# A change to a kernel

A Trainium2 kernel in raw Bass. Each change is traced through the code before it is run; then its result is given, and at the end why.

## The inputs

From the reference program:

~~~python
D_MODEL = 1024
BATCH = 1
SEQ = 512
DEPTH = 1
CHUNK = 64
Q_BLOCK = 128
EPS = 1e-6
D_MIX = D_MODEL
M_HEADS = 4
M_WIDTH = D_MIX // 2
M_HEAD_DIM = M_WIDTH // M_HEADS
CONV_WIDTH = 4
A_HEADS = 4
A_WIDTH = D_MIX - M_WIDTH
A_HEAD_DIM = A_WIDTH // A_HEADS
A_QK_DIM = A_HEAD_DIM // 2
IN_SIZES = (2 * M_WIDTH, M_WIDTH, M_WIDTH, M_HEADS, M_HEADS, A_WIDTH, A_WIDTH, A_WIDTH)
IN_COLS = sum(IN_SIZES)
IN_SPLITS = tuple(int(s) for s in np.cumsum(IN_SIZES)[:-1])
N_GROUPS = 4
EXPERTS_PER_GROUP = 8
N_EXPERTS = N_GROUPS * EXPERTS_PER_GROUP
TOP_K = 2
D_EXPERT = D_MODEL // 2
MOE_BLOCK = 256
PLE_DIM = 256
MIX_WIDTH = D_MODEL
POOL_WIDTH = MIX_WIDTH // 2
POOL_WINDOWS = (2, 4, 8, 16)
N_POOL_GROUPS = len(POOL_WINDOWS)
POOL_GROUP = POOL_WIDTH // N_POOL_GROUPS
HEAD_DIM = 64
ATTN_WIDTH = MIX_WIDTH - POOL_WIDTH
N_Q_HEADS = ATTN_WIDTH // HEAD_DIM
N_KV_HEADS = 2
GQA_GROUP = N_Q_HEADS // N_KV_HEADS
KV_WIDTH = N_KV_HEADS * HEAD_DIM
WINDOW = 128
BLOCK = 128
def setup_inputs(seed=0):
    out = dict(first_inputs(seed))
    for name, value in second_inputs(seed + 1).items():
        if name != "x":
            out[name + "_2"] = value
    return out
def setup_inputs(seed=0):
    import zlib
    import numpy as np
    out = dict(_drawn_inputs(seed))
    spreads = {}
    factors = {'norm1_w': 2.843,
     'b_igate': 64.0,
     'conv_b': 4.494,
     'm_norm_w': 3.349,
     'q_norm_w': 5.755,
     'k_norm_w': 4.75,
     'lambda_q1': 5.272,
     'a_norm_w': 3.881,
     'norm2_w': 3.847,
     'b_group': 6.177,
     'b_expert': 4.472,
     'attn_sinks_2': 200.0,
     'ln1_b_2': 2.889,
     'ln2_b_2': 3.154,
     'b_ple_gate_2': 8.0}
    for name, (base, spread) in spreads.items():
        noise = np.random.default_rng([zlib.crc32(name.encode()), seed]).standard_normal(out[name].shape)
        drawn = base * np.exp(spread * noise) if base else spread * noise
        out[name] = __import__('jax').numpy.asarray(drawn.astype(out[name].dtype))
    for name, factor in factors.items():
        out[name] = (out[name] * factor).astype(out[name].dtype)
    return out
~~~

## The kernel

This version passes the check below. Parts that the changes do not touch are left out, as marked.

~~~python
from contextlib import ExitStack
import numpy as np
import concourse.bass as bass
from concourse import mybir
F32 = mybir.dt.float32
BF16 = mybir.dt.bfloat16
F32R = mybir.dt.float32r
I32 = mybir.dt.int32
ALU = mybir.AluOpType
ACT = mybir.ActivationFunctionType
AX = mybir.AxisListType.X
P = 128
T = 512
D = 1024
TT = T // P
DT = D // P
# ... lines 17 to 30 left out
PER_EXPERT_MAX = -(-T // BLK)
BLOCKS_MAX = 2 * T // BLK + NE
BLOCKS_HELD = BLOCKS_MAX + PER_EXPERT_MAX + 2
NO_ROW = 2 * T
# ... lines 35 to 38 left out
FFT = 4 * D // P
# ... lines 40 to 68 left out
def build(nc, A, out):
# ... lines 70 to 74 left out
    with ctx:
        base = -(-nc.sbuf_base // 32) * 32
        ring = sb("ring", [P, RING, UNIT])
        X = sb("X", [P, TT, D])
        HT = sb("HT", [P, DT, T])
        M = sb("M", [P, 17920])
        def as_r(name, a, *shape):
            return nc.alloc_sbuf_tensor_at(name, [P] + list(shape), F32R, offset=base + 4 * a)
        HT_AT = RING * UNIT + TT * D
        M_AT = HT_AT + DT * T
# ... lines 85 to 91 left out
        wrow = sb("wrow", [HEADS, T])
# ... lines 93 to 109 left out
        def m(a, *shape):
            v = M[:, a:a + int(np.prod(shape))]
            if len(shape) == 2:
                v = v.rearrange("p (a b) -> p a b", a=shape[0])
            if len(shape) == 3:
                v = v.rearrange("p (a b c) -> p a b c", a=shape[0], b=shape[1])
            return v
        MV, MO = m(0, TT, 512), m(2048, TT, 512)
        QA, KA, AV = m(4096, HEADS, T), m(6144, HEADS, T), m(8192, TT, 512)
        MIXA = m(10240, HEADS, T)
        JUNK3 = m(2048, D)
        JUNK2 = m(0, 2, D)
# ... lines 122 to 126 left out
        RI, RF, RT, RB, RR, RM, REM = (m(14336 + 512 * k, T)[0:HEADS] for k in range(7))
        GTOK = m(13312, TT, 8)
        LAMIN = m(13376, 4, QK)[0:1]
        LAMP = m(13632, 2 * QK)[0:1]
        IOS, ROWV = m(10112, BLK).bitcast(I32), m(10176, 2 * TT)
        POS1H, BLK1H, BLKV = m(10240, 2 * TT, BLK), m(10752, 2 * TT, BLOCKS_HELD), m(11264, 2 * TT, BLOCKS_HELD)
        ASKED, BEGUN = m(15488, 1)[0:1], m(15489, 1)[0:1]
        ROWF, HALF2 = m(15360, BLOCKS_HELD)[0:BLK], m(15424, BLOCKS_HELD)[0:BLK]
        QKM = X[:, :, :].rearrange("p t d -> p (t d)").rearrange("p (c t) -> p c t", c=8)
        HN, G3 = m(4096, TT, D), m(0, D)
        WR = m(8192, DT, NG + NE)
        BR = m(8480, NG + NE)
        SQS = (SQD, SQM)
        UPPER, ONESB = m(15872, P // 2).bitcast(BF16), m(15936, P // 2).bitcast(BF16)
        LG = m(8704, TT, NG + NE)
        OHG, D4, EXPG = m(8848, TT, NG), m(8864, TT, NG), m(8880, TT, NG)
        E8, C8, H8, OH1, OH2 = (m(8896 + 32 * k, TT, EG) for k in range(5))
        T32, O1, O2 = (m(9056 + 128 * k, TT, NG, EG) for k in range(3))
        OHS = m(9440, TT * NE // 2).bitcast(BF16).rearrange("p (t e) -> p t e", t=TT)
        NB, BEF, ROOM = m(9568, NE), m(9600, NE), m(8896 + 32, NE)
        TH = m(9632, NE * (PER_EXPERT_MAX - 1))
        IOG, IO8 = m(9856, TT * NG), m(9872, TT * EG)
        IOG4, IO88 = m(9856, TT, NG), m(9872, TT, EG)
        RS = m(9904, 8, TT)
        P2, DM = m(9936, TT), m(9940, TT)
        RANK = m(9952, TT + 1, NE)
        XG, GAIN2 = m(0, D)[0:BLK], m(8576, D)
        XTS = as_r("XTS", M_AT + 1536, DT, 2, BLK)
        YB = m(2560, 2, 512)[0:BLK]
        SG, HIDG = m(3584, FT, BLK), m(3840, FT, BLK)
        ids = m(15232, 2 * BLOCKS_HELD)[0:BLK].bitcast(I32).rearrange("p (n o) -> p n o", o=2)
        SUM2 = m(12800, 2 * BLK)
        HIDS = as_r("HIDS", M_AT + 14720, 2, FT, BLK)
        GUS = m(15872, 2, 512)
        HI = [as_r(f"hi{u}", a, UNIT) for u, a in enumerate((HT_AT, M_AT + UNIT, M_AT + 2 * UNIT))]
        YG = m(4096, 2, TT, D)
        BM = m(12288, W2_HEADS, 2 * P)
        DISTI, BANDM = BM[:, 0, :], BM[:, 1, :]
        BIAS0 = m(17408, 2 * P)
        Q2, K2, V2, U2, DP = m(0, PAIRS, T), m(2048, T), m(2560, TT, P), m(3072, 4, T), m(5120, 4, T)
        MIX2 = m(7168, DT, T)
        PW = m(11264, 2, T)
        SC2 = m(14336, 3, 2 * 2 * P).rearrange("p n (a k) -> p n a k", a=2)
        PT2 = m(15872, 2, 512)
        ATS = [as_r(f"ats{k}", M_AT + 8192 * k, FFT // 2, T) for k in range(2)]
        SQR = m(16384, 2, T)
        split_hi = [ring_r[k] for k in HI_SLOTS]
        HTS = [v[:, :].rearrange("p (k t) -> p k t", k=DT) for v in (ring_r[X_SLOT], HI[0])]
        LNB1, LNG1 = m(0, D), m(16384, D)
        WP2 = m(16896, 4, P)
        LNG2, LNB2, BG = (HT[:, 2 * k:2 * k + 2, :].rearrange("p a b -> p (a b)") for k in range(3))
# ... lines 178 to 184 stand in the diff
        results = nc.dram_tensor("results", [NO_ROW, D], F32, kind="Internal").ap()
        full = [sem(f"bank_full{b}") for b in range(8)]
        empty = [sem(f"bank_empty{b}") for b in range(8)]
        slot_in = [sem(f"slot_in{s}") for s in range(RING)]
        unit_used = sem("unit_used")
        x_in = [sem(f"x_in{t}") for t in range(TT)]
        small_in = sem("small_in")
        wgates_in = sem("wgates_in")
        sink_in = sem("sink_in")
        router_in = sem("router_in")
        gain2_in = sem("gain2_in")
        consts = sem("consts")
        sumsq = sem("sumsq")
        ms_ready = sem("ms_ready")
        root_done = sem("root_done")
        xn_ready = sem("xn_ready")
        dve_step = sem("dve_step")
        silu_done = sem("silu_done")
        row_dve = sem("row_dve")
        row_act = sem("row_act")
        rows_done = sem("rows_done")
        lam_prod = sem("lam_prod")
        nmax_ready = sem("nmax_ready")
        ad_ready = sem("ad_ready")
        w_ready = sem("w_ready")
        fin_d_sq = sem("fin_d_sq")
        fin_m_sq = sem("fin_m_sq")
        fin_in = sem("fin_in")
        fin_ready = sem("fin_ready")
        x_kept = sem("x_kept")
        hn_ready = sem("hn_ready")
        weighted = sem("weighted")
        h_out = sem("h_out")
        r_dve = sem("r_dve")
        r_act = sem("r_act")
        oh_ready = sem("oh_ready")
        tab_ready = sem("tab_ready")
        wts_ready = sem("wts_ready")
        slots_hot = sem("slots_hot")
        idx_kept = [sem(f"idx_kept{k}") for k in range(2)]
        waits_met = sem("waits_met")
        ids_ready = sem("ids_ready")
        rows_asked = sem("rows_asked")
        rows_in = sem("rows_in")
        xt_full = sem("xt_full")
        xt_hi = sem("xt_hi")
        xt_lo = sem("xt_lo")
        w_hi = sem("w_hi")
        w_lo = sem("w_lo")
        gate_raw_used = sem("gate_raw_used")
        up_raw_used = sem("up_raw_used")
# ... lines 236 to 272 left out
        ple_in = sem("ple_in")
        ple_out = [sem(f"ple_out{k}") for k in range(3)]
# ... lines 275 to 288 left out
        def filled(eng, key):
            eng.wait_ge(full[turn[key][0]], turn[key][1] + 1)
            return ps[:, turn[key][0], :]
        def leave(ins, key):
            ins.then_inc(empty[turn[key][0]], 1)
        def left(eng, key):
            eng.wait_ge(empty[turn[key][0]], turn[key][1] + 1)
# ... lines 296 to 346 left out
        def _(pe):
            def transposes(key, bank, src, n, width=P, idn=None):
                o = open_turn(pe, key, bank)
                idn = ident[:, :] if idn is None else idn
                for c in range(n):
                    ins = pe.transpose(o[:, c * width:(c + 1) * width], src[:, c * P:(c + 1) * P], idn)
                fill_turn(ins, key)
# ... lines 354 to 417 left out
            def normed_turn(k):
                left(pe, NORMED[k])
                transposes(("T",) + NORMED[k], 6 + k % 2, (ND, NM)[k % 2], HEADS)
# ... lines 421 to 424 left out
            def scores(n):
# ... lines 426 to 428 left out
                if kind == "d":
                    if h == 0:
                        left(pe, ("T", "aq", i))
                        left(pe, ("T", "ak", i))
# ... lines 433 to 464 left out
            def filler(n):
                q, half_ = divmod(n, 2)
                if q < len(FILL_1):
                    project(*FILL_1[q], FILL_1[q], False, (half_,), FILL_BANK)
                else:
                    t, c = divmod(q - len(FILL_1), 2)
# ... lines 471 to 485 left out
                    for t in range(TT):
                        left(pe, ("mv", t))
                if h == 0:
                    open_turn(pe, ("O", i, kind), O_BANKS[i % 2])
                o = ps[:, O_BANKS[i % 2], :]
                for j in range(i + 1):
                    ins = pe.matmul(o[:, h * P:(h + 1) * P], a[:, j * P:(j + 1) * P],
                                    v[:, j, h * P:(h + 1) * P], start=(j == 0), stop=(j == i))
                if h == HEADS - 1:
                    fill_turn(ins, ("O", i, kind))
            def final_d(i):
                left(pe, ("O", i, "d"))
                transposes(("F", i, "d"), AT_BANK, ND, HEADS)
            def final_m(i):
                pe.wait_ge(fin_ready, i + 1)
                transposes(("F", i, "m"), AT_BANK, NM, HEADS)
            for n in range(len(ITEMS) + 2):
                if n < len(ITEMS):
                    scores(n)
                    filler(n)
                if n == 1:
                    normed_turn(len(NORMED) - 1)
                if n >= 2:
                    outputs(n - 2)
                if 1 <= n <= len(ITEMS):
                    turned(n - 1)
                if 7 <= n < 23 and (n - 7) % 4 == 0:
                    final_d((n - 7) // 4)
                if 23 <= n < 35 and (n - 23) % 4 == 0:
                    final_m((n - 23) // 4)
            E = NG + NE
            def turn_h(t):
                for c in range(2):
                    pe.wait_ge(hn_ready, t + 1 + (c if t == TT - 1 else 0))
                    transposes(("h2", t, c), 2 + (2 * t + c) % 4, HN[:, t, c * 512:(c + 1) * 512], 4)
            def route(t):
                left(pe, ("h2", t, 0))
                left(pe, ("h2", t, 1))
                for k in range(DT):
                    ins = pe.matmul(ps[:, 7, t * E:(t + 1) * E], HT[:, k, t * P:(t + 1) * P], WR[:, k, :],
                                    start=(k == 0), stop=(k == DT - 1))
                return ins
            for c in range(2):
                out_piece(c, 2, 0, DT, c)
            final_m(TT - 1)
            turn_h(0)
            turn_h(1)
            out_piece(0, 3, 0, DT, 0)
            pe.wait_ge(router_in, 64)
            open_turn(pe, "route", 7)
            route(0)
            route(1)
# ... lines 538 to 543 stand in the diff
                c, t = divmod(n, TT)
                o = open_turn(pe, ("pl", n), n % 4)
                for k in range(2):
# ... lines 547 to 558 stand in the diff
            for t in range(TT + 1):
                for j in range(min(t + 1, TT)):
# ... lines 561 to 574 stand in the diff
                for k in range(DT):
                    ins = pe.transpose(ps[:, 6, k * BLK:(k + 1) * BLK], XG[:, k * P:(k + 1) * P], ident[0:BLK, 0:BLK])
                ins.then_inc(xt_full, 1)
            def expert_block(e, g, odd, last, ahead):
                raw = expert_slots(odd)
                def product(u, part):
                    until(pe, w_lo if part else w_hi, e * 7 + (2 * u + 3))
                    w = (ring_r[raw[u]] if part else HI[u])[:, :].rearrange("p (k c) -> p k c", k=DT)
                    for k in range(DT):
                        ins = pe.matmul(ps[:, u, :], XTS[:, k, :, :].rearrange("p s b -> p (s b)"), w[:, k, :],
                                        start=(part == 1 and k == 0), stop=(part == 0 and k == DT - 1))
                    return ins
                def summed(u):
                    until(pe, gu_out, g * 2 + (u + 1))
                    for f in range(FT):
                        bank = 7 if u == 1 and f >= 2 else 2 + u
                        ins = pe.matmul(ps[:, bank, f * BLK:(f + 1) * BLK], GUS[:, u, f * P:(f + 1) * P],
                                        SUM2[:, 0:BLK], start=True, stop=True)
                        if u == 1 and f == 1:
                            ins.then_inc(sum_full, 1)
                    ins.then_inc(sum_full, 1)
                until(pe, xt_lo, g + 1)
                product(0, 1).then_inc(gate_raw_used, 1)
                product(0, 0).then_inc(gate_full, 1)
                product(1, 1).then_inc(up_raw_used, 1)
                product(1, 0).then_inc(up_full, 1)
                summed(0)
                summed(1)
                turn_rows(g + 1)
                until(pe, y_left, g * 2 + 1)
                until(pe, w_lo, e * 7 + 7)
                w_rest = ring_r[raw[2]][:, :].rearrange("p (k c) -> p k c", k=FT)
                w_top = HI[2][:, :].rearrange("p (k c) -> p k c", k=FT)
                for pair in range(2):
                    until(pe, hid_hi, g * 2 + (pair + 1))
                    for c in range(2):
                        for f in (2 * pair, 2 * pair + 1):
                            ins = pe.matmul(ps[0:BLK, 4 + c, :], HIDS[:, 0, f, :], w_rest[:, f, c * 512:(c + 1) * 512],
                                            start=(f == 0), stop=False)
                ins.then_inc(down_raw_used, 1)
                until(pe, hid_ready, g + 1)
                for c in range(2):
                    for a in range(2):
                        for f in range(FT):
                            ins = pe.matmul(ps[0:BLK, 4 + c, :], HIDS[:, a, f, :], w_top[:, f, c * 512:(c + 1) * 512],
                                            start=False, stop=(a == 1 and f == FT - 1))
                    ins.then_inc(y_full, 1)
            pe.wait_ge(tab_ready, 1)
            pe.wait_ge(consts2, N_CONSTS2)
            turn_rows(0)
            each_expert(pe, expert_block)
            for t in range(TT):
# ... lines 627 to 651 left out
            def pooled(n):
                for q in range(POOL_STEP * n, min(POOL_STEP * (n + 1), 4 * DT)):
                    c, k = divmod(q, DT)
# ... lines 655 to 664 left out
            def scores2(n):
                i, j = divmod(n, PAIRS)
# ... lines 667 to 673 left out
            def turned2(n):
                i, j = divmod(n, PAIRS)
# ... lines 676 to 682 left out
            def outputs2(n):
                i, j = divmod(n, PAIRS)
# ... lines 685 to 805 left out
        def _(sp):
            W1, W2, RT_ = A["w_in"][0], A["w_in_2"][0], None
            cols_of = {"mq": C_MQ, "mk": C_MK, "mo": C_MO, "aq": C_AQ, "ak": C_AK, "av": C_AV, "mv": C_MV}
            def load(u):
# ... lines 810 to 812 left out
                def put(d, src):
                    sp.dma_start(d, src).then_inc(slot_in[s], 16)
# ... lines 815 to 818 left out
                elif u.startswith("out"):
                    put(k8, columns(A["w_out"][0], 512 * int(u[3]), 512))
                elif u == "q2":
                    for h in range(W2_HEADS):
                        c = P * (h % PAIRS) + QK * (h // PAIRS)
                        put(k8[:, :, c:c + QK], columns(W2, 512 + QK * h, QK))
                elif u == "kv2":
                    put(dst[:, 0:DT * 2 * P].rearrange("p (k c) -> p k c", k=DT), columns(W2, 1024, 256))
                elif u == "pool2":
                    put(k8, columns(W2, 0, 512))
                elif u.startswith("mix"):
                    w = A["w_out_2"][0][:, 512 * int(u[3]):512 * int(u[3]) + 512]
                    put(k8[:, 0:4, :], w[0:512].rearrange("(k p) c -> p k c", p=P))
                    for a in range(2):
                        rows_ = w[512 + 256 * a:768 + 256 * a].rearrange("(j d) c -> d j c", d=QK)
                        put(k8[a * QK:(a + 1) * QK, 4:8, :], rows_)
                elif u.startswith("up"):
                    put(k8, columns(A["w_ff1_2"][0], 512 * int(u[2:]), 512))
                elif u.startswith("down"):
                    n = int(u[4:])
                    put(dst.rearrange("p (k c) -> p k c", k=4),
                        A["w_ff2_2"][0][512 * n:512 * n + 512].rearrange("(k p) c -> p k c", p=P))
                else:
                    put(k8, columns(A["w_ple_gate_2"][0], 512 * int(u[4]), 512))
            def load_expert(e, odd):
                for s, w, k in zip(expert_slots(odd), ("w_gate", "w_up", "w_down"), (DT, DT, FT)):
                    src = A[w][0, bass.ds(e, 1)].rearrange("e (p k) c -> p (e k) c", p=P)
                    yield s, ring[:, s, :].rearrange("p (k c) -> p k c", k=k), src
            def small(dst, src, s=small_in):
                sp.dma_start(dst, src).then_inc(s, 16)
            def row(name, q):
                return A[name][0].rearrange("(q c) -> q c", q=q)
            small(PROWS[R_N1:R_N1 + 8], row("norm1_w", 8))
            small(PROWS[R_N2:R_N2 + 8], row("norm2_w", 8))
            small(PROWS[R_CB:R_CB + 8], row("conv_b", 8))
            small(PROWS[R_CW:R_CW + 32], A["conv_w"][0].rearrange("w (c p) -> (w c) p", p=P))
            small(PROWS[R_MN:R_MN + 1], A["m_norm_w"])
            small(PROWS[R_AN:R_AN + 1], A["a_norm_w"])
            small(PROWS[R_PS:R_PS + 4], row("pool_scale_2", 4))
            for c in range(2):
                small(PROWS[R_QN:R_QN + 1, c * QK:(c + 1) * QK], A["q_norm_w"])
                small(PROWS[R_KN:R_KN + 1, c * QK:(c + 1) * QK], A["k_norm_w"])
            small(wgates[:, :, :], A["w_in"][0][:, C_GATES:C_GATES + 8].rearrange("(k p) c -> p k c", p=P), wgates_in)
            for k, nm in enumerate(("lambda_q1", "lambda_k1", "lambda_q2", "lambda_k2")):
                small(LAMIN[:, k, :], A[nm])
            small(rg[:, 0:1], A["b_igate"].rearrange("o h -> h o"))
            small(rg[:, 1:2], A["b_fgate"].rearrange("o h -> h o"))
            sp.dma_start(sink[:, :], A["attn_sinks_2"].to_broadcast([P, W2_HEADS])).then_inc(sink_in, 16)
            for n, u in enumerate(UNITS_1):
                if n >= len(RAW_SLOTS):
                    used_up(sp, UNITS_1[n - len(RAW_SLOTS)])
                load(u)
            last_use = {1: "mv", 0: "mo", 2: "mo", 5: "mo", 3: "out0", 4: "out1"}
            first_loads = {s: (dst, src) for odd in range(2) for s, dst, src in load_expert(odd, odd)}
            for s, u in last_use.items():
# ... lines 874 to 879 stand in the diff
                sp.wait_ge((gate_raw_used, up_raw_used, down_raw_used)[k], end)
            with sp.Fori(1, NE // 2) as ii:
                for odd in range(2):
                    for k, (s, dst, src) in enumerate(load_expert(2 * ii + odd, odd)):
                        freed(2 * ii + (odd - 2), k)
                        sp.dma_start(dst, src).then_inc(slot_in[s], 16)
            for n, u in enumerate(UNITS_2):
                if n < RING:
                    if n == 3:
                        sp.wait_ge(yg_in[TT - 1], 32)
                    freed(NE - 2 + n // 3, n % 3)
                else:
                    used_up(sp, before_in_slot[u])
                load(u)
            for k in range(3):
                sp.wait_ge(ple_out[k], 16 * len(range(k, 2 * TT, 3)))
            for c in range(2):
                used_up(sp, ("down6", "down7")[c])
                sp.dma_start(OUT2[:, c, :, :], ple_rows.rearrange("(t p) c -> p t c", p=P)[:, :, c * 512:(c + 1) * 512]).then_inc(ple_back[c], 16)
            res = out[0].rearrange("(t p) c -> p t c", p=P)
            for n in range(2 * TT):
                c, t = divmod(n, TT)
                sp.wait_ge(out_ready, n + 1)
                sp.dma_start(res[:, t, c * 512:(c + 1) * 512], OUT2[:, c, t, :]).then_inc(stored, 16)
            sp.wait_ge(stored, 16 * 2 * TT)
        @block.gpsimd
        def _(pool):
            made = [0]
            def const(ins, wait=False):
                ins.then_inc(consts, 1)
                made[0] += 1
                if wait:
                    pool.wait_ge(consts, made[0])
            def select(t, pattern, base, mult, op, fill, wait=False):
                const(pool.affine_select(out=t, in_=t, pattern=pattern, base=base, channel_multiplier=mult,
                                         compare_op=op, fill=fill), wait)
            const(pool.memset(ident[:, :], 0.0))
            const(pool.memset(identb[:, :], 0.0))
            const(pool.memset(maskc[:, :], 0.0))
            const(pool.memset(headsel[:, :, :], 0.0))
            const(pool.memset(maskk[:, :], 0.0))
            const(pool.memset(ones[:, :], 1.0))
            const(pool.memset(half[:, :], -0.5))
            const(pool.memset(idx[:, 1, :], NO_ROW))
            const(pool.memset(tab[:, 0, 0:1], 0))
            const(pool.iota(inv16[:, :], [[1, 16]], base=1, channel_multiplier=0,
                            allow_small_or_imprecise_dtypes=True), True)
            select(ident[:, :], [[-1, P]], 0, 1, ALU.not_equal, 1.0)
            select(identb[:, :], [[-1, P]], 0, 1, ALU.not_equal, 1.0)
            select(maskc[:, :], [[-1, P]], 0, 1, ALU.is_ge, NEG)
            select(headsel[:, :, :], [[-1, HEADS], [0, P]], 0, 1, ALU.not_equal, 1.0)
# ... lines 931 to 978 left out
            def gather_rows():
                pool.indirect_dma_start(
                    out=XG, out_offset=None, in_=h_rows,
                    in_offset=bass.IndirectOffsetOnAxis(idx[:, 0, 0:1], 0),
                    bounds_check=T - 1, oob_is_err=False).then_inc(rows_in, 16)
# ... lines 984 to 1006 left out
            for n in range(TT, 2 * TT):
                left(pool, ("pl", n))
# ... lines 1009 to 1018 left out
            for g, w in enumerate(POOL_WINDOWS):
                left(pool, ("u2", g))
                src, k, sh = U2[:, g, :], 0, 1
                while sh < w:
                    dst = PW[:, k, :]
                    step(pool.tensor_copy(dst[:, 0:sh], src[:, 0:sh]), False)
                    step(pool.tensor_tensor(dst[:, sh:T], src[:, sh:T], src[:, 0:T - sh], ALU.add))
# ... lines 1026 to 1028 left out
                step(pool.tensor_scalar(dst[:, w:T], src[:, w:T], 1.0 / w, None, ALU.mult))
# ... lines 1030 to 1033 left out
        def _(act):
            xt = A["x"][0].rearrange("(t p) c -> p t c", p=P)
# ... lines 1036 to 1044 left out
            def unit_hi(units, j, before, s_hi):
# ... lines 1046 to 1049 left out
                act.activation(split_hi[j % 2][:, :], ring[:, s, :], ACT.Copy).then_inc(s_hi, 1)
            def hi_1(j, part):
                if part == 0:
# ... lines 1053 to 1056 left out
                c = slice(part * UNIT // 2, (part + 1) * UNIT // 2)
                act.activation(split_hi[j % 2][:, c], ring[:, place[SPLIT_1[j]][0], c], ACT.Copy).then_inc(w1_hi, 1)
            hi_1(0, 0)
            hi_1(0, 1)
            for t in range(TT):
# ... lines 1062 to 1065 left out
                act.activation(HTS[0][:, :, t * P:(t + 1) * P], HT[:, :, t * P:(t + 1) * P], ACT.Copy).then_inc(x1_hi, 1)
# ... lines 1067 to 1069 left out
            leave(act.activation(lamc[:, 0:2], ps[:, 7, 0:2], ACT.Exp), "lam")
# ... lines 1071 to 1076 left out
            act.activation(RT, RT, ACT.Exp).then_inc(row_act, 1)
# ... lines 1078 to 1081 left out
            act.activation(REM, RM, ACT.Exp, scale=-1.0).then_inc(row_act, 1)
# ... lines 1083 to 1095 left out
            def normed_out(k):
                u, n = NORMED[k]
                key = ("T", u, n)
                q = filled(act, key).rearrange("p (h t) -> p h t", h=HEADS)
                dst, gain = (QA, R_QN) if u == "aq" else (KA, R_KN)
                leave(act.activation(dst[:, :, n * P:(n + 1) * P], q, ACT.Copy, scale=prm[:, gain:gain + 1]), key)
# ... lines 1102 to 1109 left out
            def exps(n):
                i, h, kind = ITEMS[n]
                W = (i + 1) * P
                if kind == "d":
# ... lines 1114 to 1116 left out
                    for c in range(2):
                        leave(act.activation(EE[:, c, 0:W], filled(act, ("S", n, c))[:, 0:W], ACT.Exp,
                                       bias=st[:, 18 + 8 * (n % 2) + c:19 + 8 * (n % 2) + c], scale=QK ** -0.5,
                                       accum_out=st[:, 20 + 8 * (n % 2) + c:21 + 8 * (n % 2) + c]), ("S", n, c))
                else:
# ... lines 1122 to 1126 left out
                    leave(act.activation(DD[:, 0:W], p[:, 0:W], ACT.Exp, bias=cols[:, 0, i, h:h + 1]), ("S", n, 0))
            def filled_out(q):
                u, t = FILL_1[q]
                dst, func = {"av": (AV, ACT.Copy), "mv": (MV, ACT.Copy), "mo": (MO, ACT.Sigmoid)}[u]
                leave(act.activation(dst[:, t, :], filled(act, (u, t)), func), (u, t))
            def squared_d(i):
                act.activation(SQD, filled(act, ("O", i, "d")), ACT.Square).then_inc(fin_d_sq, 1)
            def squared_m(i):
                act.wait_ge(fin_in, i + 1)
                act.activation(SQM, NM, ACT.Square).then_inc(fin_m_sq, 1)
            def final_out(i, kind):
                dst, gain = (MIXA, R_AN) if kind == "d" else (HT, R_MN)
                key = ("F", i, kind)
                q = filled(act, key).rearrange("p (h t) -> p h t", h=HEADS)
                leave(act.activation(dst[:, 0:HEADS, i * P:(i + 1) * P], q, ACT.Copy, scale=prm[:, gain:gain + 1]), key)
            def square_x(t):
                if t:
                    act.wait_ge(sumsq, TT + 8 + t)
                act.activation(JUNK3, X[:, t, :], ACT.Square, accum_out=st[:, 4 + t:5 + t]).then_inc(sumsq, 1)
            for n in range(len(ITEMS) + 2):
                if n == N_D:
                    for t in range(TT):
                        act.dma_start(HN[:, t, :], xt[:, t, :]).then_inc(x_in[t], 16)
                if n < len(ITEMS):
                    exps(n)
                if n == 1:
                    normed_out(len(NORMED) - 1)
                if n in (0, 1):
                    hi_1(5, n)
                if n in (8, 9):
                    hi_1(6, n - 8)
                if n % 2 and n // 2 < len(FILL_1):
                    filled_out(n // 2)
                if 5 <= n < 21 and (n - 5) % 4 == 0:
                    squared_d((n - 5) // 4)
                if 21 <= n and (n - 21) % 4 == 0:
                    squared_m((n - 21) // 4)
                if 1 <= n <= N_D:
                    key, W = ("AT", n - 1), (ITEMS[n - 1][0] + 1) * P
                    leave(act.activation(ATD[:, 0:W], filled(act, key)[:, 0:W], ACT.Copy), key)
                if 7 <= n < 23 and (n - 7) % 4 == 0:
                    final_out((n - 7) // 4, "d")
                if 23 <= n and (n - 23) % 4 == 0:
                    final_out((n - 23) // 4, "m")
                if n == N_D + 4:
                    act.dma_start(GAIN2, A["norm2_w"].to_broadcast([P, D])).then_inc(gain2_in, 16)
                    small(WR[:, :, 0:NG], A["w_group"][0].rearrange("(p k) c -> p k c", p=P), router_in)
                    small(WR[:, :, NG:NG + NE], A["w_expert"][0].rearrange("(p k) c -> p k c", p=P), router_in)
                    small(BR[:, 0:NG], A["b_group"].to_broadcast([P, NG]), router_in)
                    small(BR[:, NG:NG + NE], A["b_expert"].to_broadcast([P, NE]), router_in)
                if n == len(ITEMS):
                    for t in range(2):
                        left(act, ("o", 0, t))
                        left(act, ("o", 1, t))
                        left(act, ("S", n - 1, 1))
                        act.activation(X[:, t, :], HN[:, t, :], ACT.Copy).then_inc(x_kept, 1)
                    for t in range(2):
# ... lines 1184 to 1189 stand in the diff
            left(act, ("o", 0, 2))
            left(act, ("o", 1, 2))
            square_x(2)
            store_rows(0)
            store_rows(1)
            act.wait_ge(sumsq, TT + 8 + TT - 1)
            for c in range(2):
                left(act, ("o", c, TT - 1))
                acc = (7, 82)[c]
                act.activation(JUNK3[:, c * 512:(c + 1) * 512], X[:, TT - 1, c * 512:(c + 1) * 512], ACT.Square,
# ... lines 1200 to 1226 stand in the diff
                if a == 0:
                    act.wait_ge(slot_in[s], raw_loads(e, odd, s))
                act.activation(HI[u][:, c], ring[:, s, c], ACT.Copy).then_inc(w_hi, 1)
            def rows_hi(g):
                act.wait_ge(xt_full, g + 1)
                act.activation(XTS[:, :, 0, :], ps[:, 6, :].rearrange("p (k b) -> p k b", k=DT), ACT.Copy).then_inc(xt_hi, 1)
            def block_act(e, g, odd, last, ahead):
                def gate_or_up(u):
                    act.wait_ge((gate_full, up_full)[u], g + 1)
                    act.activation(GUS[:, u, :].rearrange("r (f p) -> r f p", f=FT),
                                   ps[:, u, :].rearrange("r (p f) -> r f p", f=FT), ACT.Copy).then_inc(gu_out, 1)
                gate_or_up(0)
                if ahead:
                    weights_hi(e + 1, 0, 1 - odd)
                gate_or_up(1)
                act.wait_ge(sum_full, g * 3 + 1)
                act.activation(SG, ps[:, 2, 0:FT * BLK].rearrange("p (f b) -> p f b", f=FT),
                               ACT.Silu).then_inc(sg_ready, 1)
                if ahead:
                    weights_hi(e + 1, 1, 1 - odd)
                for pair in range(2):
                    act.wait_ge(hid_gated, g * 2 + (pair + 1))
                    f = slice(2 * pair, 2 * pair + 2)
                    act.activation(HIDS[:, 0, f, :], HIDG[:, f, :], ACT.Copy).then_inc(hid_hi, 1)
                rows_hi(g + 1)
                if ahead:
                    for part in range(2, 5):
                        weights_hi(e + 1, part, 1 - odd)
                act.wait_ge(y_out, g * 16 + 16)
                for c in range(2):
                    act.wait_ge(y_full, g * 2 + (c + 1))
                    act.activation(YB[:, c, :], ps[0:BLK, 4 + c, :], ACT.Copy).then_inc(y_left, 1)
                if ahead:
                    for part in range(5, 7):
                        weights_hi(e + 1, part, 1 - odd)
            filled(act, "route")
            act.wait_ge(h_out, 16 * TT)
            for part in range(7):
                if part == 5:
# ... lines 1266 to 1273 stand in the diff
            for k in range(3):
                act.wait_ge(ple_out[k], 16 * len(range(k, 2 * TT, 3)))
            each_expert(act, block_act)
            blocks = act.value_load(tab[0:1, 0, NE:NE + 1], min_val=0, max_val=BLOCKS_MAX)
            act.wait_ge(y_out, blocks * 16 + 16)
            act.wait_ge(rows_in, blocks * 16 + 32)
            for t in range(TT):
                for k in range(2):
                    act.dma_start(YG[:, k, t, :], results[k * T + t * P:k * T + (t + 1) * P, :]).then_inc(yg_in[t], 16)
            for t in range(TT):
                leave(act.activation(HT[:, 0:4, t * P:(t + 1) * P],
                                     filled(act, ("x3", t, 0)).rearrange("p (k t) -> p k t", k=4), ACT.Copy), ("x3", t, 0))
            act.dma_start(WP2, A["w_pool_2"][0].rearrange("g c d -> c g d")).then_inc(wp_in, 16)
            for n in range(PAIRS):
                leave(act.activation(Q2[:, n, :], filled(act, ("q2", n)), ACT.Copy), ("q2", n))
            leave(act.activation(K2, filled(act, "k2"), ACT.Copy), "k2")
            leave(act.activation(V2, filled(act, "v2").rearrange("p (t d) -> p t d", t=TT), ACT.Copy), "v2")
            def pt_out(n):
                lo = 1 if n < PAIRS else 0
                dst, src = (v.rearrange("p (a b q) -> p a b q", a=2, b=2)[:, :, lo:2, :]
                            for v in (PT2[:, n % 2, :], filled(act, ("PT", n))))
                leave(act.activation(dst, src, ACT.Copy), ("PT", n))
            for n in range(19):
                if n < 16:
                    lo = P if n < PAIRS else 0
                    b = 32 + 8 * (n % 3)
                    act.wait_ge(nmax2, n + 1)
                    for a in range(2):
                        act.activation(SC2[:, n % 3, a, lo:], SC2[:, n % 3, a, lo:], ACT.Exp,
                                       bias=st[:, b + 2 + a:b + 3 + a], accum_out=st[:, b + 4 + a:b + 5 + a]).then_inc(exp2, 1)
                    act.activation(st[:, b + 6:b + 8], st[:, b + 6:b + 8], ACT.Exp).then_inc(exp2, 1)
                if 2 <= n <= 17:
                    pt_out(n - 2)
                for c in range(4):
                    if n == (DT * c + DT - 1) // POOL_STEP + 1:
                        leave(act.activation(U2[:, c, :], filled(act, ("u2", c)), ACT.Copy), ("u2", c))
                if n >= 6 and (n - 6) % 4 == 0:
                    i = (n - 6) // 4
                    leave(act.activation(MIX2[:, 4:8, i * P:(i + 1) * P],
                                         filled(act, ("O2", i)).rearrange("p (j q) -> p j q", j=PAIRS), ACT.Copy), ("O2", i))
            act.dma_start(LNB1, A["ln1_b_2"].to_broadcast([P, D])).then_inc(ln_in, 16)
            for g in range(4):
                leave(act.activation(MIX2[:, g, :], filled(act, ("pw", g)), ACT.Copy, scale=prm[:, R_PS + g:R_PS + g + 1]), ("pw", g))
            act.dma_start(LNG1, A["ln1_g_2"].to_broadcast([P, D])).then_inc(ln_in, 16)
            def ff_unit_hi(j):
                unit_hi(SPLIT_2, j, FF_UNITS[j - 2] if j >= 2 else f"mix{j}", ff_w_hi)
            ff_unit_hi(0)
            for t in range(TT):
                for c in range(2):
                    act.activation(HTS[0][:, 4 * c:4 * c + 4, t * P:(t + 1) * P],
                                   filled(act, ("h1", t, c)).rearrange("p (k t) -> p k t", k=4), ACT.Copy).then_inc(h1_hi, 1)
            for j, u in enumerate(FF_UNITS):
                ff_unit_hi(j + 1)
                if u[:-1] == "up":
                    for f in range(4 * int(u[-1]), 4 * int(u[-1]) + 4):
# ... lines 1329 to 1332 left out
                        act.activation(ATS[0][:, f % 16, :], SQR[:, f % 2, :], ACT.Copy).then_inc(at_hi, 1)
                if u == "up7":
                    for dst, nm in ((LNG2, "ln2_g_2"), (LNB2, "ln2_b_2"), (BG, "b_ple_gate_2")):
                        act.dma_start(dst, A[nm].to_broadcast([P, D])).then_inc(late_in, 16)
            for t in range(TT):
                for c in range(2):
# ... lines 1339 to 1341 left out
                    act.activation(H5S[0][a], o, ACT.Copy).then_inc(h5_hi, 1)
# ... lines 1343 to 1348 left out
        def _(vec):
# ... lines 1350 to 1361 left out
            def ms1(t):
                vec.wait_ge(sumsq, t + 1)
                mean_square(t, st[:, t:t + 1], D)
# ... lines 1365 to 1389 left out
            def lo_1(j, part):
                s = place[SPLIT_1[j]][0]
                c = slice(part * UNIT // 2, (part + 1) * UNIT // 2)
                vec.wait_ge(w1_hi, 2 * j + part + 1)
# ... lines 1394 to 1407 left out
            def conv(c):
# ... lines 1409 to 1414 left out
                for s in (1, 2, 3):
                    ins = vec.scalar_tensor_tensor(out=e[:, s:T], in0=p[:, 0:T - s], scalar=w[3 - s], in1=e[:, s:T],
# ... lines 1417 to 1430 left out
            step(vec.tensor_copy(rg[:, 8:8 + TT], RB[:, P - 1:T:P]))
# ... lines 1432 to 1455 left out
            for k, nm in enumerate(NORMED):
# ... lines 1457 to 1460 left out
                if k >= 2:
                    filled(vec, ("T",) + NORMED[k - 2])
# ... lines 1463 to 1489 left out
                leave(vec.tensor_tensor_reduce(AM[n % 2][:, 0:W], filled(vec, ("S", n, 1))[:, 0:W], DD[:, 0:W], HD ** -0.5, 0.0,
                                               ALU.mult, ALU.add, st[:, d:d + 1]), ("S", n, 1))
# ... lines 1492 to 1541 left out
            def ms2(t):
                vec.wait_ge(sumsq, TT + 8 + t + 1)
                mean_square(root("n2", t), st[:, 4 + t:5 + t], D)
# ... lines 1545 to 1561 left out
            for n in range(len(ITEMS) + 2):
# ... lines 1563 to 1578 left out
                if n % 2 and len(FILL_1) <= n // 2 < N_D:
                    t, c = divmod(n // 2 - len(FILL_1), 2)
# ... lines 1581 to 1605 left out
            step(vec.tensor_scalar(st[:, 83:84], st[:, 7:8], 1.0 / D, EPS, ALU.mult, ALU.add))
# ... lines 1607 to 1610 left out
            vec.scalar_tensor_tensor(out=msv[:, last, 0:1], in0=st[:, 82:83], scalar=1.0 / D, in1=st[:, 83:84],
# ... lines 1612 to 1616 left out
            leave(vec.tensor_copy(HT[:, 0:4, (TT - 1) * P:T],
# ... lines 1618 to 1627 left out
            vec.tensor_tensor(D4, LG[:, :, 0:NG], over(RS[:, 0, :].unsqueeze(2), TT, NG), ALU.subtract).then_inc(r_dve, 1)
# ... lines 1629 to 1632 left out
            vec.wait_ge(r_dve, 1)
# ... lines 1634 to 1650 left out
            vec.tensor_tensor(DM, RS[:, 3, :], RS[:, 2, :], ALU.subtract).then_inc(r_dve, 1)
# ... lines 1652 to 1674 left out
            vec.wait_ge(r_act, 2)
            step(vec.tensor_reduce(RS[:, 4, :], EXPG, AX, ALU.add))
            step(vec.scalar_tensor_tensor(out=RS[:, 5, :], in0=P2, scalar=1.0, in1=RS[:, 4, :], op0=ALU.add, op1=ALU.mult))
            step(vec.reciprocal(wts[:, 0, :], RS[:, 5, :]))
            vec.tensor_tensor(wts[:, 1, :], wts[:, 0, :], P2, ALU.mult).then_inc(wts_ready, 1)
            leave(vec.tensor_scalar(ROWF, filled(vec, "slots")[0:BLK, 0:BLOCKS_HELD], float(NO_ROW), None, ALU.add), "slots")
            left(vec, "slots")
            step(vec.tensor_scalar(HALF2, ROWF, float(T), -float(T), ALU.is_ge, ALU.mult))
# ... lines 1683 to 1685 left out
            def weights_lo(e, part, odd):
                u, a, b = PARTS[part]
                s, c = expert_slots(odd)[u], slice(a, b)
                vec.wait_ge(w_hi, e * 7 + (part + 1))
# ... lines 1690 to 1695 left out
            def block_vec(e, g, odd, last, ahead):
# ... lines 1697 to 1708 left out
                if ahead:
                    for part in range(1, 7):
                        weights_lo(e + 1, part, 1 - odd)
            vec.wait_ge(rows_asked, 1)
            for part in range(3):
                weights_lo(0, part, 0)
            rows_lo(0)
            for part in range(3, 7):
                weights_lo(0, part, 0)
# ... lines 1718 to 1736 left out
            def biased(n):
                i, j = divmod(n, PAIRS)
# ... lines 1739 to 1833 left out
            def gate_in_(n):
                c, t = divmod(n, TT)
# ... lines 1836 to 1840 left out
            for n in range(2 * TT):
                c, t = divmod(n, TT)
# ... lines 1843 to 1850 left out
_OUT = (1, T, D)
# ... lines 1852 to 1864 left out
~~~

## The check

Each version is built for the chip and then run in the instruction-level simulator with its race detector on. The run must end, and the outputs must be finite and agree with the reference within bounds. A version can fail by a data race, a semaphore race, a deadlock, NaN or inf, wrong values, a read of memory that it has not written, or a refusal by the build. The simulator fills memory that was never written with NaN and refuses most reads of bytes that still belong to an earlier tile.

## Change 1, to the kernel above

~~~diff
--- before.py
+++ after.py
@@ -178,7 +178,7 @@
         H5S = [as_r(f"h5s{k}", M_AT + a, DT, T) for k, a in enumerate((0, 8192))]
         GT = m(4096, 2, 512)
         OUT2 = m(12288, 2, TT, 512)
-        PLEW, PIN, PET, PLE3 = m(12928, 2, D), m(1536, TT, 2 * P), m(16896, 2, T), m(2560, 3, 512)
+        PLEW, PIN, PET, PLE3 = m(12928, 2, D), m(1024, TT, 2 * P), m(16896, 2, T), m(2560, 3, 512)
         ps = ctx.enter_context(nc.psum_tensor("ps", [P, 8, 512], F32))
         h_rows = nc.dram_tensor("h_rows", [T, D], F32, kind="Internal").ap()
         ple_rows = nc.dram_tensor("ple_rows", [T, D], F32, kind="Internal").ap()
@@ -538,6 +538,9 @@
             turn_h(2)
             out_piece(1, 3, 0, DT, 1)
             route(2)
+            pe.wait_ge(ple_in, 32)
+            for t in range(TT):
+                transposes(("pt", t), t, PIN[:, t, :], 2)
             turn_h(3)
             fill_turn(route(3), "route")
             def extra(n):
@@ -547,12 +550,9 @@
                     ins = pe.matmul(o, PET[:, k, t * P:(t + 1) * P], PLEW[:, k, c * 512:(c + 1) * 512],
                                     start=(k == 0), stop=(k == 1))
                 fill_turn(ins, ("pl", n))
-            pe.wait_ge(ple_in, 32)
-            for t in range(TT):
-                transposes(("pt", t), 4 + t % 2, PIN[:, t, :], 2)
             for t in range(TT):
                 left(pe, ("pt", t))
-            for n in range(2):
+            for n in range(4):
                 extra(n)
             pe.wait_ge(oh_ready, 1)
             o = open_turn(pe, "rank", 6)
@@ -561,14 +561,14 @@
                     ins = pe.matmul(o[:, t * NE:(t + 1) * NE], UPPER if j == t else ONESB,
                                     OHS[:, j, :], start=(j == 0), stop=(j == min(t, TT - 1)))
             fill_turn(ins, "rank")
-            for n in range(2, 5):
+            for n in range(4, 6):
                 extra(n)
             pe.wait_ge(slots_hot, 1)
             o = open_turn(pe, "slots", 7)
             for j in range(2 * TT):
                 ins = pe.matmul(o[0:BLK, 0:BLOCKS_HELD], POS1H[:, j, :], BLKV[:, j, :], start=(j == 0), stop=(j == 2 * TT - 1))
             fill_turn(ins, "slots")
-            for n in range(5, 8):
+            for n in range(6, 8):
                 extra(n)
             def turn_rows(g):
                 until(pe, rows_in, g * 16 + 16)
@@ -874,6 +874,10 @@
                 used_up(sp, u)
                 dst, src = first_loads[s]
                 sp.dma_start(dst, src).then_inc(slot_in[s], 16)
+            for n in range(2 * TT):
+                c, t = divmod(n, TT)
+                left(sp, ("pl", n))
+                sp.dma_start(ple_rows[t * P:(t + 1) * P, c * 512:(c + 1) * 512], PLE3[:, n % 3, :]).then_inc(ple_out[n % 3], 16)
             sp.wait_ge(tab_ready, 1)
             def freed(e, k):
                 end = sp.value_load(tab[0:1, 0, bass.ds(e + 1, 1)], min_val=1, max_val=BLOCKS_MAX)
@@ -1184,6 +1188,8 @@
                         act.wait_ge(x_kept, t + 1)
                         square_x(t)
             final_out(TT - 1, "m")
+            act.dma_start(PIN, A["p_2"][0, 0].rearrange("(t p) c -> p t c", p=P)).then_inc(ple_in, 16)
+            act.dma_start(PLEW, A["w_ple_2"][0].rearrange("(k p) c -> p k c", p=P)).then_inc(ple_in, 16)
             def store_rows(u):
                 act.wait_ge(hn_ready, u + 1 if u < TT - 1 else TT + 1)
                 act.dma_start(h_rows[u * P:(u + 1) * P, :], HN[:, u, :]).then_inc(h_out, 16)
@@ -1200,27 +1206,18 @@
                                accum_out=st[:, acc:acc + 1]).then_inc(sumsq, 1)
                 if c == 0:
                     store_rows(2)
-            act.dma_start(PLEW, A["w_ple_2"][0].rearrange("(k p) c -> p k c", p=P)).then_inc(ple_in, 16)
-            act.dma_start(PIN, A["p_2"][0, 0].rearrange("(t p) c -> p t c", p=P)).then_inc(ple_in, 16)
+            for t in range(TT):
+                leave(act.activation(PET[:, :, t * P:(t + 1) * P],
+                                     filled(act, ("pt", t))[:, 0:2 * P].rearrange("p (k t) -> p k t", k=2), ACT.Copy), ("pt", t))
             leave(act.activation(HT[:, 4:8, (TT - 1) * P:T],
                                  filled(act, ("h2", TT - 1, 1)).rearrange("p (k t) -> p k t", k=4), ACT.Copy), ("h2", TT - 1, 1))
             store_rows(3)
-            for t in range(TT):
-                leave(act.activation(PET[:, :, t * P:(t + 1) * P],
-                                     filled(act, ("pt", t))[:, 0:2 * P].rearrange("p (k t) -> p k t", k=2), ACT.Copy), ("pt", t))
             def extra_out(n):
-                c, t = divmod(n, TT)
                 if n >= 3:
                     act.wait_ge(ple_out[n % 3], 16 * (n // 3))
                 leave(act.activation(PLE3[:, n % 3, :], filled(act, ("pl", n)), ACT.Copy), ("pl", n))
-                left(act, ("pl", n))
-                act.dma_start(ple_rows[t * P:(t + 1) * P, c * 512:(c + 1) * 512], PLE3[:, n % 3, :]).then_inc(ple_out[n % 3], 16)
-            extra_out(0)
-            extra_out(1)
             act.wait_ge(r_dve, 1)
             act.activation(EXPG, D4, ACT.Exp).then_inc(r_act, 1)
-            act.wait_ge(r_dve, 2)
-            act.activation(P2, DM, ACT.Exp).then_inc(r_act, 1)
             def weights_hi(e, part, odd):
                 u, a, b = PARTS[part]
                 s, c = expert_slots(odd)[u], slice(a, b)
@@ -1266,8 +1263,11 @@
                     filled(act, "slots")
                     act.wait_ge(wts_ready, 1)
                 weights_hi(0, part, 0)
-                if part in (0, 1, 2, 4, 5, 6):
-                    extra_out((2, 3, 4, None, 5, 6, 7)[part])
+                extra_out(part)
+                if part == 2:
+                    act.wait_ge(r_dve, 2)
+                    act.activation(P2, DM, ACT.Exp).then_inc(r_act, 1)
+            extra_out(7)
             act.wait_ge(tab_ready, 1)
             rows_hi(0)
             act.preload_act_table(ACT.Silu)
~~~

### Trace

1. The hunks in order.
 - `PIN` moves from m(1536) to m(1024); 4·256 = 1024 words, so M 1024..2048.
 - PE: `wait_ge(ple_in, 32)` and the `("pt", t)` transposes move between `route(2)` and `turn_h(3)`, and their banks change from `4 + t % 2` to `t`.
 - PE: the `extra` calls are regrouped as 0–3, 4–5, 6–7 around `rank` and `slots`.
 - SP: eight `ple_rows` stores now sit after the first expert loads and before `tab_ready`, with `left(sp, ("pl", n))` and `ple_out[n % 3]`.
 - ACT: the `PIN` and `PLEW` loads move to just after `final_out(TT - 1, "m")`.
 - ACT: the `PET` copies move ahead of the `("h2", 3, 1)` copy; `extra_out` loses its store; `extra_out(0)`, `(1)` and the `P2` exponent leave the place before `weights_hi`.
 - ACT: the part loop calls `extra_out(part)` each trip, runs `P2` after part 2, and `extra_out(7)` follows the loop.

2. Who else holds M 1024..2048 when `PIN` arrives? MV is m(0, 4, 512) = 0..2048, read by PE in `outputs`. The DMA follows `final_out(3, "m")` on ACT, whose `filled(act, ("F", 3, "m"))` needs `final_m(TT - 1)`, issued on PE after all `outputs`. The Trainium skill's tensor-engine page says matmuls start and complete in program order, so the MV reads have ended. ACT's own writes of MV precede those reads through `left(pe, ("mv", t))`.

3. JUNK3 is 2048..3072 and is still written by `square_x(2)` and the two half squares after the load. The old place 1536..2560 would overlap it; the new end, 2048, touches it exactly and does not overlap. G3 and XG end at 1024. JUNK2 covers 0..2048, but its users are left out.

4. `PLEW` is 12928..14976, written earlier than before. Printed earlier tenants are GTOK, LAMIN, LAMP, RI and RF, which belong to the gate and lambda work; SUM2 ends at 12928 and HIDS starts at 14720 but is first written in the experts. The addresses of EE, DD, NM, SQM and similar are left out. Their work on items feeds `fin_ready`, then `final_m(3)`, then `final_out(3, "m")`, so tenants of the attention stage finish first. The same chain covers `PET`, 16896..17920, written later still.

5. Can PE open banks 0..3 for pt? The previous turns are `("o",0,3)` in bank 0, `("o",1,3)` in bank 1, `("h2",2,0)` in bank 2 and `("h2",2,1)` in bank 3, since 2 + 4 % 4 = 2 and 2 + 5 % 4 = 3. `route(2)` has already waited for both h2 turns to be left. The two o turns were filled earlier on PE; ACT also waits for them with `left(act, ("o", c, TT - 1))` before the pt copies, so those are emptied by another engine without help from PE's later code. The body of `open_turn` is left out, but banks and keys are passed to it at the call.

6. Is there a cycle around ACT here? ACT issues both loads, then waits for o(·,2), `hn_ready`, `sumsq` and o(·,3), which need PE work only up to `out_piece(1, 3, ...)`. Then it copies pt 0..3, then h2(3,1). PE gives pt 0..3 first, then `turn_h(3)`, the same order. `ple_in` reaches 32 only when both loads have landed in full, so sharing it is sound. `turn_h(3)` uses banks 4 and 5, whose earlier h2(1) turns `route(1)` found left.

7. Run the pl pipeline. PE waits for all pt left, then fills pl 0..3 in banks 0..3, and goes to `rank` after `oh_ready`; bank 6 is untouched. `extra(4)` in bank 0 needs pl 0 left, `extra(5)` in bank 1 needs pl 1 left. ACT leaves these in parts 0 and 1, after `filled(act, "route")` and `h_out` at 64. Neither needs rank or slots.

8. ACT part 2 leaves pl 2, then waits `r_dve` 2. VectorE issues that with `DM`, printed before its `wait_ge(r_act, 2)`. `EXPG` still gives `r_act` 1 earlier, and `P2` gives 2. Could rank on the way hold it? PE needs only `oh_ready` for rank, with nothing of ACT between. Part 3 leaves pl 3; part 4 needs pl 4, filled after rank and pl 0's leave. Part 5 waits for `slots`, before which PE must do pl 4 and pl 5: their banks were left in parts 0 and 1. `wts_ready` follows `r_act` 2, already met. Then pl 5, 6, 7 are taken; PE fills 6 and 7 after slots, with banks 2 and 3 long free. The order is acyclic.

9. Does moving `P2` past the HI writes harm it? P2 is m(9936) and DM m(9940), inside HI[2] at 8192..12288. `product` waits for w_hi 3, 5 and 7 for units 0, 1, 2, so HI[2] needs parts 5 and 6, guarded by slots and `wts_ready`. Parts 0–2 go to HI[0] over HT, guarded by the filled route; HI[1] over HN is guarded by `h_out`. The table of PARTS itself is left out.

10. PLE3 slots. For n = 0 SP waits for the leave of pl 0, attached to ACT's copy, then stores. For n = 3 ACT waits `ple_out[0] >= 16`; for n = 6, 32; for n = 7, `ple_out[1] >= 32`, from n = 1 and 4. One store per semaphore is in flight at a time, so the counts are unambiguous. The removed `left(act, ("pl", n))` went with the store; SP now carries it. PLE3 slot 0 meets JUNK3 at 2560..3072: the squares go through `sumsq`, VectorE and `hn_ready` before `store_rows(3)` on ACT, ahead of `extra_out(0)`.

11. Can SP stall this? Its preceding waits are `used_up` of mv, mo, out0, out1, spent by `out_piece(1, 3, ...)`. The loads that `weights_hi(0, ...)` needs are issued before the new stores. After pl 7, SP goes on to `tab_ready`; nothing printed before that needs SP's later loads.

12. Tail users. YB at 2560..3584 overwrites PLE3, and ACT still waits for all `ple_out` totals before `each_expert`. XTS at 1536..2560 overlaps PIN, but `rows_hi(0)` waits `xt_full` from PE, after the transposes. Expert writes to banks 0..3 follow `xt_lo`, after `xt_hi`, which ACT issues after `extra_out(7)`. The pool's `left(pool, ("pl", n))` for 4..7 still names each bank's last pl turn. SP's final `ple_rows` read waits for the totals 48, 48, 32.

13. Forecast: no printed line yields a fault. The riskiest access is the early `PIN` load over MV, closed by `filled(act, ("F", 3, "m"))`; the next is the SP store ring, closed by `act.wait_ge(ple_out[n % 3], 16 * (n // 3))`. Residual doubt lies in unseen tenants of JUNK2 and of the PLEW and PET ranges. A pass is expected.

Verdict before the run: it passes the check (chance of passing: 83 in 100).

### Result

The version passed the check. It also gave the right result on a Trainium2 chip.

## Why change 1 passed

A near version failed with a data race:

~~~text
RaceCondition: Single-core race (core 0)
WRITE(M) without proper synchronization with prior op WRITE(M) that updates ple_in to 16, but this WRITE only waited on ple_in >= 0. The prior op is SDMA packets on HWDGE queue of Activation (qActDynamicHW) engines 0,1,2,3,4,5,6,7,8,9,10,11,12,13,14,15 (#13 on engine 0).
Prior Instruction I-6616 : ACT DMACopy out=[dt.float32@M_set+1536:[[17920, 128], [256, 4], [1, 256]]] in=[dt.float32@in_p_2_set:[[256, 128], [32768, 4], [1, 256]]] queue=qActDynamicHW mode=Copy oob_is_err=True cce_op=AluOpType.bypass single_packet=False ant_dge_precooked=True  update:S[ple_in]+=16
[cut]
~~~

From that version to this one:

~~~diff
--- before.py
+++ after.py
@@ -179,5 +179,5 @@
         GT = m(4096, 2, 512)
         OUT2 = m(12288, 2, TT, 512)
-        PLEW, PIN, PET, PLE3 = m(12928, 2, D), m(1536, TT, 2 * P), m(16896, 2, T), m(2560, 3, 512)
+        PLEW, PIN, PET, PLE3 = m(12928, 2, D), m(1024, TT, 2 * P), m(16896, 2, T), m(2560, 3, 512)
         ps = ctx.enter_context(nc.psum_tensor("ps", [P, 8, 512], F32))
         h_rows = nc.dram_tensor("h_rows", [T, D], F32, kind="Internal").ap()
~~~

The near version had `PIN` at m(1536), words 1536..2560 of `M`. The load is now issued right after `final_out(TT - 1, "m")`, ahead of `square_x(2)` and the two half squares. Those still write `JUNK3 = m(2048, D)`, words 2048..3072, so 512 words overlapped.

The message names `I-6616`, the DMA into `M_set+1536`, as the prior write, and a later write to `M` that "only waited on ple_in >= 0". The second instruction is cut; likely it is `square_x(2)`, the first printed write to JUNK3 after the load.

In the passing kernel before the change, the load stood after those squares, so none of them followed it. The move took that protection away. Here `m(1024, TT, 2 * P)` replaces it: 4·256 = 1024 words, 1024..2048, which ends exactly where JUNK3 starts. ACT therefore needs no wait on `ple_in` before the squares.

The new place lies inside MV, 0..2048. PE read it in `outputs`, before `final_m(TT - 1)`, and ACT takes `filled(act, ("F", 3, "m"))` before the load.

The rule is the Trainium skill's DMA page: only the full completion increment shows that the data has landed. Following the DMA on the issuing queue does not order a compute write after it. The message applies the same rule.

The trace in hindsight. Step 3 decided it: it gave JUNK3 as 2048..3072, said the old place would overlap, and found that the new end only touches. The near run confirms that.

Step 9 has a false line: "`product` waits for w_hi 3, 5 and 7 for units 0, 1, 2". `product` is called for units 0 and 1 only, at 3 and 5; unit 2 waits `w_lo` at `e * 7 + 7`.

Step 4's claim that the attention tenants "finish first" rested on left-out addresses, and HI[2] needing parts 5 and 6 rested on the left-out table PARTS. The pass settles the JUNK2, PLEW and PET doubts for the simulated run; the right chip result agrees. Step 13 ranked the MV overlap as riskiest, whereas the near break was at JUNK3.

To carry over. When a DMA load is moved earlier on its issuing queue, compare its destination range with every scratch write that now follows it before a wait on its semaphore. Scratch buffers such as JUNK3 count even though nobody reads their contents.
